# A change to a kernel

A Trainium2 kernel in Tile. Each change is traced through the code before it is run; then its result is given, and at the end why.

## The inputs

From the reference program:

~~~python
D_MODEL = 1024
BATCH = 1
SEQ = 256
DEPTH = 1
POOL_WINDOWS = (2, 4, 8, 16)
POOL_GROUPS = len(POOL_WINDOWS)
POOL_WIDTH = D_MODEL // 2
POOL_GROUP_DIM = POOL_WIDTH // POOL_GROUPS
ATTN_HEADS = 8
HEAD_DIM = 64
ATTN_WIDTH = ATTN_HEADS * HEAD_DIM
MOBA_BLOCK = 256
MOBA_TOPK = 3
MOBA_Q_CHUNK = 64
ROPE_THETA = 500000.0
ROT_DIM = HEAD_DIM // 4
N_BRANCHES = 2
IN_PROJ_WIDTH = POOL_WIDTH + 3 * ATTN_WIDTH + N_BRANCHES * D_MODEL
PEER_HEADS = 8
PEER_NKEYS = 128
PEER_EXPERTS = PEER_NKEYS * PEER_NKEYS
PEER_QDIM = 256
PEER_HALF = PEER_QDIM // 2
PEER_TOPK = 16
PEER_TOKEN_CHUNK = 128
EPS = 1e-6
NEG = -1e30
CHUNK = 64
N_HEADS_A = 8
N_HEADS_B = 8
D_A = N_HEADS_A * HEAD_DIM
D_B = N_HEADS_B * HEAD_DIM
D_MIX = D_A + D_B
N_LEFT_CHUNKS = 8
BAND_CHUNKS = N_LEFT_CHUNKS + 1
REL_CLIP = 128
Q_BLOCK = 128
D_FF = 2816
CONV_WIDTH = 3
LN_EPS = 1e-5
DEEPNORM_ALPHA = (2.0 * DEPTH) ** 0.25
DEEPNORM_BETA = (8.0 * DEPTH) ** -0.25
PROJ_COLS = 3 * D_A + N_HEADS_A + 3 * D_B
def setup_inputs(seed=0):
    out = dict(first_inputs(seed))
    for name, value in second_inputs(seed + 1).items():
        if name != "x":
            out[name + "_2"] = value
    return out
def setup_inputs(seed=0):
    import zlib
    import numpy as np
    out = dict(_drawn_inputs(seed))
    spreads = {}
    factors = {'b_ada': 4.549,
     'norm_mix_g': 8.0,
     'pool_scale': 3.049,
     'norm_ffn_g': 18.483,
     'norm_final_g': 2.731,
     'b_forget_2': 37.784,
     'rel_bias_2': 3.541,
     'ln1_b_2': 2.828,
     'conv_b_2': 6.493,
     'ln2_b_2': 2.839}
    for name, (base, spread) in spreads.items():
        noise = np.random.default_rng([zlib.crc32(name.encode()), seed]).standard_normal(out[name].shape)
        drawn = base * np.exp(spread * noise) if base else spread * noise
        out[name] = __import__('jax').numpy.asarray(drawn.astype(out[name].dtype))
    for name, factor in factors.items():
        out[name] = (out[name] * factor).astype(out[name].dtype)
    return out
~~~

## The kernel

This version passes the check below. Parts that the changes do not touch are left out, as marked.

~~~python
from contextlib import ExitStack
import concourse.bass as bass
import concourse.tile as tile
from concourse import mybir
from concourse._compat import with_exitstack
F32 = mybir.dt.float32
F32R = mybir.dt.float32r
I32 = mybir.dt.int32
U32 = mybir.dt.uint32
AF = mybir.ActivationFunctionType
OP = mybir.AluOpType
AX = mybir.AxisListType
T, D = 256, 1024
KC = D // 128
NKEY = 128
NH, K = 8, 16
BIG = 1e30
EPS = 1e-6
LN_EPS = 1e-5
ALPHA = 2.0 ** 0.25
D_FF = 2816
FC = D_FF // 128
class Weights:
    def __init__(self, nc, pool, blocks, raw_ahead, split_ahead):
        self.nc, self.pool, self.blocks = nc, pool, blocks
        self.raw_ahead, self.split_ahead = raw_ahead, split_ahead
        self.raw, self.parts, self.ring, self.n_raw, self.n_split = {}, {}, set(), 0, 0
        self.limit, self.queue = len(blocks), nc.sync
    def _tile(self, i, tag, dt, bufs):
        a, b = self.blocks[i][1]
        t = self.pool.tile([128, 1056], dt, tag=tag, name=tag, bufs=bufs)
        return t[:, :a * b].rearrange("p (a b) -> p a b", a=a)
    def _split(self, i):
        raw = self.raw[i]
        if not self.blocks[i][2]:
            self.parts[i] = raw
            return
        hi = self._tile(i, "hi", F32R, self.split_ahead)
        lo = self._tile(i, "lo", F32R, self.split_ahead)
        self.nc.scalar.copy(hi, raw)
        self.nc.vector.tensor_tensor(lo, raw, hi.bitcast(F32), op=OP.subtract)
        self.parts[i] = (hi, lo)
        self.ring.discard(i)
    def place(self, i, t):
        a, b = self.blocks[i][1]
        self.raw[i] = t[:, :a * b].rearrange("p (a b) -> p a b", a=a)
        self.queue.dma_start(self.raw[i], self.blocks[i][0])
    def prefetch(self, upto=None):
        upto = min(len(self.blocks) if upto is None else upto, self.limit)
        while self.n_raw < upto and (self.n_raw in self.raw or len(self.ring) < self.raw_ahead):
            i = self.n_raw
            if i not in self.raw:
                self.raw[i] = self._tile(i, "raw", F32, self.raw_ahead)
                self.queue.dma_start(self.raw[i], self.blocks[i][0])
                self.ring.add(i)
            self.n_raw += 1
    def ensure(self, first, upto):
        self.ring = {i for i in self.ring if i >= first}
        self.prefetch()
        while self.n_split < min(upto, self.n_raw):
            self._split(self.n_split)
            self.n_split += 1
            self.prefetch()
    def get(self, i, ahead=None):
        self.ensure(i, i + (ahead or self.split_ahead))
        return self.parts.pop(i)
class Steps:
    def __init__(self, *gens):
        self.gens = list(gens)
    def run(self, n=1):
        for _ in range(n):
            while self.gens:
                try:
                    next(self.gens[0])
                    break
                except StopIteration:
                    self.gens.pop(0)
    def drain(self):
        while self.gens:
            self.run()
@with_exitstack
def fused_blocks_kernel(ctx: ExitStack, tc: tile.TileContext, a, out: bass.AP):
    nc = tc.nc
    ctx.enter_context(tc.manual_schedule())
    const = ctx.enter_context(tc.tile_pool(name="const", bufs=1))
    big = ctx.enter_context(tc.tile_pool(name="big", bufs=1))
    wpool = ctx.enter_context(tc.tile_pool(name="wpool", bufs=1))
    ps = ctx.enter_context(tc.tile_pool(name="ps", bufs=1, space=bass.MemoryType.PSUM))
    def slot(tag, name, dt=F32):
        return big.tile([128, 2048], dt, tag=tag, name=name)
    def slot3(tag, name, a_, dt=F32):
        return slot(tag, name, dt).rearrange("p (a b) -> p a b", a=a_)
    def mm_tile(name="mm"):
        return ps.tile([128, 512], F32, tag="mm", name=name, bufs=2)
    def aux_tile(name="aux"):
        return ps.tile([128, 512], F32, tag="aux", name=name, bufs=2)
    def mm3(o, lh, ll, rh, rl, first, last):
        nc.tensor.matmul(o, lh, rh, start=first, stop=False)
        nc.tensor.matmul(o, lh, rl, start=False, stop=False)
        nc.tensor.matmul(o, ll, rh, start=False, stop=last)
    def split(hi, lo, src):
        nc.scalar.copy(hi, src)
        nc.vector.tensor_tensor(lo, src, hi.bitcast(F32), op=OP.subtract)
    blocks, W = [], {}
    def block(src, shape, do_split=True):
        blocks.append((src, shape, do_split))
        return len(blocks) - 1
    def cols(key, w, c0, n):
        src = w[:, c0:c0 + n].rearrange("(k p) f -> p k f", p=128)
        W[key] = [block(src[:, k:k + 4], (4, n)) for k in range(0, w.shape[0] // 128, 4)]
    def add_dot(n):
        W["dot", n] = block(a["w_ada_t"][n * 128:(n + 1) * 128].rearrange("p (o f) -> p o f", o=1), (1, 1024), False)
    def add_ada(g, kc, half):
        c0 = g * 2048 + half * 1024
        W["ada", g, kc, half] = block(a["w_ada"][0][kc * 128:(kc + 1) * 128, c0:c0 + 1024]
                                      .rearrange("p (o f) -> p o f", o=2), (2, 512), False)
    def in_block(j, g):
        src = a["w_in"][0][g * 512:(g + 1) * 512, j * 256:(j + 1) * 256].rearrange("(k p) f -> p k f", p=128)
        W.setdefault(("in", j), []).append(block(src, (4, 256)))
    FIRST = (2, 3, 4, 5)
    for g in range(2):
        for kc in range(4 * g, 4 * g + 4):
# ... lines 123 to 131 left out
    for j in range(4):
        for key, name in (("bp", "w_branch_pool"), ("ba", "w_branch_attn")):
            cols((key, j), a[name][0], j * 256, 256)
            add_ada(*later.pop(0))
    for j in range(4):
        cols(("out", j), a["w_out"][0], j * 256, 256)
    for j in range(8):
        cols(("wq", j), a["peer_wq"][0], j * 256, 256)
    in2_order = [1544, 2056, 2568, 1800, 2312, 2824, 256, 768, 1280, 0, 512, 1024]
    for c0 in in2_order:
        cols(("in2", c0), a["w_in_2"][0], c0, 264 if c0 == 1280 else 256)
    w_out2 = a["w_out_2"][0].rearrange("(k p) f -> p k f", p=128)
    for g in (1, 0):
        for j in range(4):
            W["out2", g, j] = block(w_out2[:, 4 * g:4 * g + 4, j * 256:(j + 1) * 256], (4, 256))
    w_up, w_down = a["w_up_2"][0], a["w_down_2"][0]
    for j in range(FC // 2 + 1):
        if j < FC // 2:
            cols(("up", j, 0), w_up, j * 256, 256)
            cols(("up", j, 1), w_up, D_FF + j * 256, 256)
        if j > 0:
            for kc in (2 * j - 2, 2 * j - 1):
                W["down", kc] = block(w_down[kc * 128:(kc + 1) * 128].rearrange("p (o f) -> p o f", o=1), (1, 1024))
    ws = Weights(nc, wpool, blocks, 7, 4)
    side, ada_side = [Steps()], [Steps()]
    def ends(outs, i, kc, n):
        return kc == 0 and i == 0, kc == n - 1 and i == len(outs) - 1
    def token_major(key, acts, outs, steps=(1, 1), shared=True):
        n = len(W[key]) * 4
        for g, i in enumerate(W[key]):
            w = ws.get(i)
            for t, o in enumerate(outs):
                ts = slice(t * 128, (t + 1) * 128)
                for k in range(4):
                    kc = 4 * g + k
                    h, l = acts(kc)
                    mm3(o, h[:, ts], l[:, ts], w[0][:, k, :], w[1][:, k, :], *(ends(outs, t, kc, n) if shared else (kc == 0, kc == n - 1)))
            ada_side[0].run()
            side[0].run(steps[g])
    def feature_major(key, acts, outs, steps=(1, 1)):
        n = len(W[key]) * 4
        for g, i in enumerate(W[key]):
            w = ws.get(i)
            for f, o in enumerate(outs):
                fs = slice(f * 128, (f + 1) * 128)
                for k in range(4):
                    kc = 4 * g + k
                    h, l = acts(kc)
                    mm3(o, w[0][:, k, fs], w[1][:, k, fs], h, l, *ends(outs, f, kc, n))
            ada_side[0].run()
            side[0].run(steps[g])
    def parts(hi, lo):
        return lambda kc: (hi[:, kc, :], lo[:, kc, :])
    def halves(o):
        return [o[:, 0:256], o[:, 256:512]]
    def pair3(o):
        return o.rearrange("p (c t) -> p c t", c=2)
    c_col = const.tile([128, 2, KC], F32, name="c_col")
    nc.sync.dma_start(c_col[:, 0], a["c_t"])
    ada_buf = slot3("A", "ada_buf", 2)
    c_all, ada_out = ada_buf[:, 0], ada_buf[:, 1]
    nc.sync.dma_start(c_all, a["c"].to_broadcast([128, D]))
    xT = slot3("B", "xT", KC)
    nc.sync.dma_start(xT, a["x_t"])
    vcol = const.tile([128, 76], F32, name="vcol")
    nc.sync.dma_start(vcol, a["cols1"])
    ws.prefetch(6)
    ident = const.tile([128, 128], F32, name="ident")
    nc.scalar.dma_start(ident, a["ident"])
    es = ExitStack()
    tmp = es.enter_context(tc.tile_pool(name="tmp1", bufs=2))
    pp = es.enter_context(tc.tile_pool(name="pp1", bufs=1, space=bass.MemoryType.PSUM))
    ones = const.tile([128, 128], F32, name="ones")
    nc.vector.memset(ones, 1.0)
    eps_t = const.tile([128, 2], F32, name="eps_t")
# ... lines 207 to 211 left out
    G_MIX, P_SCALE, G_FFN, G_FIN = 48, 56, 60, 68
    modc = const.tile([128, 48], F32, name="modc")
    def square_sums(o, sq, dcs):
        for dc in dcs:
            for t in range(2):
                nc.tensor.matmul(o[:, t:t + 1], sq[:, dc, t * 128:(t + 1) * 128], ones[:, 0:1],
                                 start=dc == 0 and t == 0, stop=dc == KC - 1 and t == 1)
    def rstd_rows(o, rstd):
        nc.scalar.activation(rstd, o[:, 0:2], AF.Sqrt, bias=eps_t[:, 0:1], scale=1.0 / D)
        nc.vector.reciprocal(rstd, rstd)
        rows = o[:, 128:384]
        for t in range(2):
            nc.tensor.matmul(rows[:, t * 128:(t + 1) * 128], rstd[:, t:t + 1].to_broadcast([128, 128]), ident,
                             start=t == 0, stop=t == 1)
        return rows
    def softmax(tmp, neg):
        mn = tmp.tile([128, 2], F32, tag="mn", name="mn")
        sm = tmp.tile([128, 2], F32, tag="sm", name="sm")
        p = tmp.tile([128, 384], F32, tag="p", name="p", bufs=3)
# ... lines 231 to 240 left out
    def attention(pp, tmp, qT, kT, v, logits, y_hi, y_lo, heads=range(8)):
        p, pts, yp = {}, {}, {}
        for i in range(8 + 3):
            if 0 <= i - 2 < 8:
                h = heads[i - 2]
                pt = pp.tile([128, 384], F32, tag="s", name="pt", bufs=2)
                for n in range(3):
                    nc.tensor.transpose(pt[:, n * 128:(n + 1) * 128], p[h][:, n * 128:(n + 1) * 128], ident)
                pts[h] = tmp.tile([128, 384], F32, tag="pts", name="pts")
                nc.scalar.copy(pts[h], pt)
            if 0 <= i - 3 < 8:
                h = heads[i - 3]
                c, b = h // 2, 64 * (h % 2)
                if b == 0:
                    yp[c] = pp.tile([128, 256], F32, tag="y", name="yp", bufs=1)
# ... lines 256 to 262 left out
            if i < 8:
                h = heads[i]
                c, b = h // 2, 64 * (h % 2)
                sc = pp.tile([128, 384], F32, tag="s", name="sc", bufs=2)
# ... lines 267 to 272 left out
                neg = tmp.tile([128, 384], F32, tag="neg", name="neg")
# ... lines 274 to 277 left out
    rstd = const.tile([128, 2], F32, name="rstd")
    nc.scalar.activation(sq, xT, AF.Square)
    xn = slot3("F", "xn", KC)
    def mod_dot(n):
        w = ws.get(W["dot", n], 1)
        nc.vector.scalar_tensor_tensor(ada_out, w[:, 0], 1.0, c_all, op0=OP.mult, op1=OP.mult, accum_out=modc[:, n:n + 1])
    mod_row = {}
    def modulation():
        for g in (1, 2):
            mp = pp.tile([128, 512], F32, tag="o", name="mp")
            for kc in range(KC):
                for half in range(2):
# ... lines 290 to 294 left out
                    if (kc, half) == (KC - 1, 1):
                        mod_row[g] = tmp.tile([128, 512], F32, tag="modrow", name="modrow", bufs=1)
# ... lines 297 to 300 left out
    def mod_columns(g):
        mt = aux_tile("mt")
        for b in range(4):
            nc.tensor.transpose(mt[:, b * 128:(b + 1) * 128], mod_row[g][:, b * 128:(b + 1) * 128], ident)
        v = mt.rearrange("p (b j r) -> p j b r", b=4, j=4)[:, :, :, 0]
        s = slice(16 * g, 16 * g + 16)
        nc.vector.tensor_tensor(modc[:, s].rearrange("p (j b) -> p j b", j=4), v,
                                vcol[:, s].rearrange("p (j b) -> p j b", j=4), op=OP.add)
    A1 = const.tile([128, KC], F32, name="A1")
    def subtract(lo, full, hi):
        nc.vector.tensor_tensor(lo, full, hi.bitcast(F32), op=OP.subtract)
    def affine_split(his, los, fulls, srcs, scales, biases, between=None):
        last = None
        for hi, lo, f, src, scale, bias in zip(his, los, fulls, srcs, scales, biases):
            nc.scalar.activation(hi, src, AF.Identity, bias=bias, scale=scale)
            nc.vector.tensor_scalar(f, src, scale, bias, op0=OP.mult, op1=OP.add)
            if last:
                subtract(*last)
            last = (lo, f, hi)
            if between:
                next(between, None)
        subtract(*last)
    def blocks_of(t):
        return [t[:, kc, :] for kc in range(KC)]
    def columns(t, c0=0):
        return [t[:, c0 + kc:c0 + kc + 1] for kc in range(KC)]
    hh, hl = slot3("C", "hh", KC, F32R), slot3("D", "hl", KC, F32R)
    full = (tmp.tile([128, 256], F32, tag="mtmp", name="mtmp", bufs=3) for _ in range(KC))
# ... lines 329 to 333 left out
    qk_ps = [mm_tile(), mm_tile()] + [pp.tile([128, 512], F32, tag=tag, name="qk_ps") for tag in ("o", "y")]
    raws = {}
    def rope(j):
        rp = aux_tile("rp")
        nc.tensor.matmul(rp, rot, raws[j], start=True, stop=True)
        t = tmp.tile([128, 2, 256], F32, tag="rtmp", name="rtmp")
        nc.vector.tensor_tensor(t, pair3(rp), cs[:, 1:2, :].to_broadcast([128, 2, 256]), op=OP.mult)
        dst = qk[:, 2 * (j - 2):2 * (j - 2) + 2, :]
        nc.vector.tensor_tensor(dst, pair3(raws[j]), cs[:, 0:1, :].to_broadcast([128, 2, 256]), op=OP.mult)
        nc.vector.tensor_tensor(dst, dst, t, op=OP.add)
    for g in range(2):
        ks = slice(4 * g, 4 * g + 4)
        for kc in range(4 * g, 4 * g + 4):
# ... lines 347 to 360 left out
        if g == 0:
            rot = tmp.tile([128, 128], F32, name="rot", bufs=1)
            nc.scalar.dma_start(rot, a["rot"])
            cs = tmp.tile([128, 2, 256], F32, name="cs", bufs=1)
            nc.scalar.dma_start(cs, a["rope"])
        for j, o in zip(FIRST, qk_ps):
# ... lines 367 to 372 left out
            if g == 1:
                if j > FIRST[0]:
                    rope(j - 1)
                raws[j] = tmp.tile([128, 512], F32, tag="qraw", name="qraw")
                nc.scalar.activation(raws[j], o, AF.Copy, scale=-0.125 if j < 4 else 1.0)
    rope(FIRST[-1])
    cmask = const.tile([128, 384], F32, name="cmask")
# ... lines 380 to 382 left out
    pw = tmp.tile([128, 4, 128], F32, name="pw", bufs=1)
# ... lines 384 to 387 left out
    c_rep = const.tile([128, KC, 32], F32, name="c_rep")
    nc.vector.tensor_copy(c_rep, c_col[:, 0, :, None].to_broadcast([128, KC, 32]))
    ada_side[0] = Steps(modulation())
    def token_block(j, dst):
        o = mm_tile()
        token_major(("in", j), h_parts, halves(o))
        c0 = (j % 2) * 256
        nc.scalar.copy(dst[:, :, c0:c0 + 256], pair3(o))
    token_block(6, vtok)
    token_block(7, vtok)
    class CausalLogits:
        add = None
        @staticmethod
        def finish(h, neg, sc):
            nc.vector.tensor_tensor(neg, sc, cmask, op=OP.add)
    def two_parts(tag, name):
        t = slot3(tag, name, 8, F32R)
        return t[:, 0:4, :], t[:, 4:8, :]
    yh, yl = two_parts("I", "y_moba")
    poh, pol = two_parts("J", "y_pool")
    def pool_steps():
        df = {}
        for i in range(5):
            if i > 0:
                g = i - 1
                o = aux_tile("pl2")
                nc.tensor.matmul(o[:, :256], pw[:, g, :], df[g], start=True, stop=True)
                m = tmp.tile([128, 256], F32, tag="pm", name="pm")
                nc.scalar.activation(m, o[:, :256], AF.Copy, scale=vcol[:, P_SCALE + g:P_SCALE + g + 1])
                split(poh[:, g, :], pol[:, g, :], m)
            if i < 4:
                gs = slice(i * 128, (i + 1) * 128)
                o = aux_tile("pl")
                nc.tensor.matmul(o[:, 0:256], utok[:, 0, gs], band[:, i, 0:256], start=True, stop=False)
                nc.tensor.matmul(o[:, 128:256], utok[:, 1, gs], band[:, i, 256:384], start=False, stop=True)
                df[i] = tmp.tile([128, 256], F32, tag="df", name="df")
                nc.scalar.copy(df[i], o[:, :256])
            yield
    side[0] = Steps(attention(pp, tmp, qT, kT, vtok, CausalLogits, yh, yl), pool_steps())
    token_block(0, utok)
    token_block(1, utok)
    gate = [slot3("E", "gate_p", KC), slot3("F", "gate_a", KC)]
    for j in range(8, 16):
        o = mm_tile()
        feature_major(("in", j), h_parts, halves(o))
        fc, b = (2 * (j - 8)) % 8, (j - 8) // 4
        if j == 11:
            nc.scalar.activation(gate[0][:, 0:6], gate[0][:, 0:6], AF.Sigmoid)
        nc.scalar.activation(gate[b][:, fc:fc + 2, :], pair3(o), AF.Copy if j < 11 else AF.Sigmoid)
    side[0].drain()
    warm = const.tile([128, 1], F32, name="warm")
    nc.scalar.activation(warm, eps_t[:, 0:1], AF.Sqrt)
    mh, ml = slot3("C", "mh", KC, F32R), slot3("D", "ml", KC, F32R)
    for j in range(4):
        m = []
        for n, (key, y) in enumerate((("bp", parts(poh, pol)), ("ba", parts(yh, yl)))):
            o = mm_tile()
            feature_major((key, j), y, halves(o))
            t = tmp.tile([128, 2, 256], F32, tag=f"m{n}", name=f"m{n}")
            nc.vector.tensor_tensor(t, pair3(o), gate[n][:, 2 * j:2 * j + 2], op=OP.mult)
            m.append(t)
        nc.vector.tensor_tensor(m[0], m[0], m[1], op=OP.add)
        split(mh[:, 2 * j:2 * j + 2, :], ml[:, 2 * j:2 * j + 2, :], m[0])
    mod_columns(2)
    A2 = const.tile([128, KC], F32, name="A2")
    nc.vector.scalar_tensor_tensor(A2, modc[:, 32:40], 1.0, vcol[:, G_FFN:G_FFN + 8], op0=OP.add, op1=OP.mult)
    sq2 = slot3("E", "sq2", KC)
    xa = slot3("A", "xa", KC)
    sq_ps = pp.tile([128, 512], F32, tag="y", name="sq_ps2")
    for j in range(4):
        o = mm_tile()
        feature_major(("out", j), parts(mh, ml), halves(o))
        if j:
            square_sums(sq_ps, sq2, (2 * j - 2, 2 * j - 1))
        for f in range(2):
            dc = 2 * j + f
            nc.vector.scalar_tensor_tensor(xT[:, dc, :], o[:, f * 256:(f + 1) * 256], modc[:, 16 + dc:17 + dc],
                                           xT[:, dc, :], op0=OP.mult, op1=OP.add)
            nc.scalar.activation(sq2[:, dc, :], xT[:, dc, :], AF.Square)
            nc.scalar.activation(xa[:, dc, :], xT[:, dc, :], AF.Copy, scale=A2[:, dc:dc + 1])
    square_sums(sq_ps, sq2, (6, 7))
    rs = rstd_rows(sq_ps, rstd)
    h2h, h2l = slot3("C", "h2h", KC, F32R), slot3("D", "h2l", KC, F32R)
    h2T = slot3("F", "h2T", KC)
    rs_sb = tmp.tile([128, 256], F32, name="rs_sb", bufs=1)
    nc.scalar.copy(rs_sb, rs)
    shift2 = columns(modc, 24)
    def h2_rest(kc):
        nc.vector.scalar_tensor_tensor(h2l[:, kc, :], xa[:, kc, :], shift2[kc], h2h[:, kc, :].bitcast(F32),
                                       op0=OP.add, op1=OP.subtract)
    for kc in (2, 4, 6):
        nc.gpsimd.tensor_tensor(xa[:, kc, :], xa[:, kc, :], rs_sb, op=OP.mult)
    for kc in range(KC):
        if kc not in (2, 4, 6):
            nc.vector.tensor_tensor(xa[:, kc, :], xa[:, kc, :], rs, op=OP.mult)
        nc.scalar.activation(h2h[:, kc, :], xa[:, kc, :], AF.Identity, bias=shift2[kc])
        if kc:
            h2_rest(kc - 1)
    h2_rest(KC - 1)
    for kc in range(KC):
        nc.scalar.activation(h2T[:, kc, :], xa[:, kc, :], AF.Identity, bias=shift2[kc])
    es.close()
    es = ExitStack()
    pp = es.enter_context(tc.tile_pool(name="pp2", bufs=1, space=bass.MemoryType.PSUM))
    kp = es.enter_context(tc.tile_pool(name="kp", bufs=2))
    iota16 = const.tile([128, 16], F32, name="iota16")
    nc.gpsimd.iota(iota16, pattern=[[1, 16]], base=0, channel_multiplier=0, allow_small_or_imprecise_dtypes=True)
    scores, experts, gsm = {}, {}, {}
    def queries(h):
        o = mm_tile()
        for g, i in enumerate(W["wq", h]):
            w = ws.get(i)
            for f in range(2):
                fs = slice(f * 128, (f + 1) * 128)
                for k in range(4):
                    kc = 4 * g + k
                    mm3(o[:, f * 256:(f + 1) * 256], w[0][:, k, fs], w[1][:, k, fs], h2h[:, kc, :], h2l[:, kc, :],
                        kc == 0 and f == 0, kc == KC - 1 and f == 1)
            if g == 0:
                yield
        qv = kp.tile([128, 512], F32, tag="qv", name="qv")
        nc.scalar.copy(qv, o)
        yield
        sp = aux_tile("sp")
        for t in range(2):
            for f in range(2):
                nc.tensor.matmul(sp[:, (2 * t + f) * 128:(2 * t + f + 1) * 128],
                                 qv[:, f * 256 + t * 128:f * 256 + t * 128 + 128], keyT[:, 2 * h + f, :],
                                 start=True, stop=True)
        scores[h] = kp.tile([128, 4, 128], F32, tag="scores", name="scores", bufs=8)
        nc.scalar.copy(scores[h], sp.rearrange("p (a b) -> p a b", a=4))
        yield
    def top16(vals, idx, src, scratch):
        nc.vector.max(vals[:, 0:8], src)
        nc.vector.max_index(idx[:, 0:8], vals[:, 0:8], src)
        yield
        nc.vector.match_replace(scratch, vals[:, 0:8], src, -3e38)
        nc.vector.max(vals[:, 8:16], scratch)
        nc.vector.max_index(idx[:, 8:16], vals[:, 8:16], scratch)
        yield
    def topk(t, h):
        s = scores[h][:, 2 * t:2 * t + 2]
        sv = kp.tile([128, 2, K], F32, tag="sv", name="sv")
        si = kp.tile([128, 2, K], U32, tag="si", name="si")
        cv = kp.tile([128, K], F32, tag="cv", name="cv")
        ci = kp.tile([128, K], U32, tag="ci", name="ci")
        scr = kp.tile([128, 256], F32, tag="scr", name="scr", bufs=1)
        for i in range(2):
            yield from top16(sv[:, i], si[:, i], s[:, i], scr[:, :128])
        cand = kp.tile([128, K, K], F32, tag="cand", name="cand", bufs=1)
        nc.vector.tensor_tensor(cand, sv[:, 0, :, None].to_broadcast([128, K, K]),
                                sv[:, 1, None, :].to_broadcast([128, K, K]), op=OP.add)
        flat = cand.rearrange("p a b -> p (a b)")
        sif = kp.tile([128, 2, K], F32, tag="sif", name="sif")
        nc.vector.tensor_copy(sif, si)
        rc = kp.tile([128, 2, K], U32, tag="rc", name="rc")
        rcf = kp.tile([128, 2, K], F32, tag="rcf", name="rcf")
        sel = kp.tile([128, 2, K], F32, tag="sel", name="sel")
        ex = kp.tile([128, K], I32, tag="ex", name="ex", bufs=3)
        experts[t, h] = ex
        def select(k0, n):
            ks = slice(k0, k0 + n)
            nc.vector.tensor_single_scalar(rc[:, 0, ks], ci[:, ks], 4, op=OP.logical_shift_right)
            nc.vector.tensor_single_scalar(rc[:, 1, ks], ci[:, ks], 15, op=OP.bitwise_and)
            nc.vector.tensor_copy(rcf[:, :, ks], rc[:, :, ks])
            yield
            for f in range(2):
                eq = kp.tile([128, K, K], F32, tag="eq", name="eq", bufs=1)
                e = eq[:, 0:n]
                nc.vector.tensor_tensor(e, rcf[:, f, ks, None].to_broadcast([128, n, K]),
                                        iota16[:, None, :].to_broadcast([128, n, K]), op=OP.is_equal)
                nc.vector.tensor_tensor(e, e, sif[:, f, None, :].to_broadcast([128, n, K]), op=OP.mult)
                nc.vector.tensor_reduce(sel[:, f, ks], e, axis=AX.X, op=OP.add)
                yield
            nc.vector.scalar_tensor_tensor(ex[:, ks], sel[:, 0, ks], float(NKEY), sel[:, 1, ks], op0=OP.mult, op1=OP.add)
        best = top16(cv, ci, flat, scr)
        if (t, h) == (0, 0):
            next(best)
            yield from select(0, 8)
            yield
            yield from best
            yield from select(8, 8)
        else:
            yield from best
            yield from select(0, 16)
        ng = kp.tile([128, 1], F32, tag="ng", name="ng")
        nc.vector.tensor_single_scalar(ng, cv[:, 0:1], -1.0, op=OP.mult)
        g = kp.tile([128, K], F32, tag="g", name="g", bufs=3)
        sm = kp.tile([128, 1], F32, tag="gs", name="gs")
        nc.scalar.activation(g, cv, AF.Exp, bias=ng, accum_out=sm)
        nc.vector.reciprocal(sm, sm)
        nc.vector.tensor_scalar(g, g, sm, None, op0=OP.mult)
        gsm[t, h] = g
        yield
    def token_rows(o, src, t, c0, n):
        for i in range(n):
            nc.tensor.transpose(o[:, i * 128:(i + 1) * 128], src[:, c0 + i, t * 128:(t + 1) * 128], ident)
    tags = {"u": ["E", "H", "I"], "v": ["J", "G", "A"]}
    tables = {"u": a["peer_u"][0], "v": a["peer_v"][0]}
    counts, rows = {"u": 0, "v": 0}, {}
    def gather(kind, unit, k):
        if k % 2 == 0:
            rows[kind] = slot3(tags[kind][counts[kind] % 3], kind + "rows", 2)
            counts[kind] += 1
        g = rows[kind][:, k % 2, :]
        nc.gpsimd.indirect_dma_start(out=g, out_offset=None, in_=tables[kind],
                                     in_offset=bass.IndirectOffsetOnAxis(ap=experts[unit][:, k:k + 1], axis=0))
        return g
    gates = slot3("K", "gates", 2)
    gate2, gfin = gates[:, 0], gates[:, 1]
    st = const.tile([128, 4], F32, name="st")
    def finish_tile(t, acc):
        y = slot3("F", "y_peer", 2)
        for n in range(2):
            s = slice(n * 512, (n + 1) * 512)
            x1 = aux_tile()
            token_rows(x1, xT, t, 4 * n, 4)
            nc.vector.tensor_tensor(y[:, 0, s], acc[:, s], gate2[:, s], op=OP.mult)
            nc.vector.tensor_tensor(y[:, 1, s], y[:, 0, s], x1, op=OP.add)
            nc.scalar.activation(y[:, 0, s], y[:, 1, s], AF.Square, accum_out=st[:, n:n + 1])
        nc.vector.tensor_tensor(st[:, 2:3], st[:, 0:1], st[:, 1:2], op=OP.add)
        nc.scalar.activation(st[:, 3:4], st[:, 2:3], AF.Sqrt, bias=eps_t[:, 0:1], scale=1.0 / D)
        nc.vector.reciprocal(st[:, 3:4], st[:, 3:4])
        for n in range(2):
            s = slice(n * 512, (n + 1) * 512)
            nc.vector.scalar_tensor_tensor(xin[:, t, s], y[:, 1, s], st[:, 3:4], gfin[:, s], op0=OP.mult, op1=OP.mult)
            o = aux_tile()
            for i in range(4):
                nc.tensor.transpose(o[:, i * 128:(i + 1) * 128], xin[:, t, (4 * n + i) * 128:(4 * n + i + 1) * 128], ident)
            o4 = o.rearrange("p (a b) -> p a b", a=4)
            hi, lo = (p[:, 4 * n:4 * n + 4, t * 128:(t + 1) * 128] for p in (xh, xl))
            split(hi, lo, o4)
    Steps(queries(0)).drain()
    h2rows = pp.tile([128, 1024], F32, tag="h2", name="h2rows")
    token_rows(h2rows, h2T, 0, 0, KC)
    next_topk = Steps(topk(0, 0), topk(0, 1))
    next_topk.run(8)
    dot = kp.tile([128, 1024], F32, tag="dot", name="dot", bufs=1)
    more_queries = Steps(queries(1))
    units = [(t, h) for t in range(2) for h in range(NH)]
    HK = K // 2
    runs = [(unit, half) for unit in units for half in range(2)]
    wgts = {}
    act = None
    for n, run in enumerate(runs + [None]):
        prev = runs[n - 1] if n else None
        if run:
            unit, half = run
            after = units[n // 2 + 1] if n // 2 + 1 < len(units) else None
            if half == 0:
                act = kp.tile([128, K], F32, tag="act", name="act")
                if after and n:
                    next_topk = Steps(topk(*after))
                if n // 2 + 2 < NH:
                    more_queries.gens.append(queries(n // 2 + 2))
            if run == ((1, 0), 0):
                h2rows = pp.tile([128, 1024], F32, tag="h2", name="h2rows")
                token_rows(h2rows, h2T, 1, 0, KC)
        if n == 12:
            xin = slot3("L", "xin", 2)
            nc.sync.dma_start(gfin, a["norm_final_g"][None, :].to_broadcast([128, D]))
            for c in range(0, KC, 4):
                o = aux_tile()
                for i in range(4):
                    nc.tensor.transpose(o[:, i * 128:(i + 1) * 128],
                                        modc[:, 40 + c + i:41 + c + i].to_broadcast([128, 128]), ident)
                nc.scalar.copy(gate2[:, c * 128:(c + 4) * 128], o)
        if prev and prev[0][1] == 0 and prev[1] == 0:
            acc = pp.tile([128, 1024], F32, tag="acc", name="acc")
        for k in range(HK):
            if run:
                u = gather("u", unit, half * HK + k)
            if prev:
                v = gather("v", prev[0], prev[1] * HK + k)
            if run:
                nc.vector.scalar_tensor_tensor(dot, u, 1.0, h2rows, op0=OP.mult, op1=OP.mult,
                                               accum_out=act[:, half * HK + k:half * HK + k + 1])
            if n == 0 and k < 3:
                more_queries.run()
            elif k in (3, 6):
                more_queries.run()
            next_topk.run(2 if n == 1 else 1)
            if prev:
                dg = kp.tile([128, 128], F32, tag="dg", name="dg", bufs=3)
                nc.scalar.activation(dg, ident, AF.Copy, scale=wgts[prev][:, k:k + 1])
                for c in range(2):
                    s = slice(c * 512, (c + 1) * 512)
                    nc.tensor.matmul(acc[:, s], dg, v[:, s], start=prev == ((prev[0][0], 0), 0) and k == 0,
                                     stop=prev == ((prev[0][0], NH - 1), 1) and k == HK - 1)
        if run:
            if half == 1:
                next_topk.drain()
            w = kp.tile([128, HK], F32, tag="wgt", name="wgt")
            ks = slice(half * HK, (half + 1) * HK)
            nc.scalar.activation(w, act[:, ks], AF.Gelu)
            nc.vector.tensor_tensor(w, w, gsm[unit][:, ks], op=OP.mult)
            wgts[run] = w
        if n == len(runs) - 1:
            nc.scalar.activation(warm, eps_t[:, 0:1], AF.Sqrt)
        if prev and prev[0][1] == NH - 1 and prev[1] == 1:
            if prev[0][0] == 0:
                xh, xl = slot3("C", "xh", KC, F32R), slot3("D", "xl", KC, F32R)
            finish_tile(prev[0][0], acc)
    es.close()
    es = ExitStack()
    pp = es.enter_context(tc.tile_pool(name="pp3", bufs=1, space=bass.MemoryType.PSUM))
    fp = es.enter_context(tc.tile_pool(name="fp", bufs=2))
    def to_features(src, hi, lo, scale, bias):
        tiles = [mm_tile(), aux_tile(), mm_tile(), aux_tile()]
        for kc in range(KC):
            for t in range(2):
                nc.tensor.transpose(tiles[kc // 2][:, (kc % 2) * 256 + t * 128:(kc % 2) * 256 + (t + 1) * 128],
                                    src[:, t, kc * 128:(kc + 1) * 128], ident)
        full = (fp.tile([128, 256], F32, tag="feat", name="feat", bufs=3) for _ in range(KC))
        affine_split(blocks_of(hi), blocks_of(lo), full, [o for t in tiles for o in halves(t)], columns(scale),
                     columns(bias))
    biases = [slot(tag, "bias")[:, :1536].rearrange("p (h s) -> p h s", h=4) for tag in "AF"]
    for i in range(2):
        nc.sync.dma_start(biases[i], a["bias"][:, 4 * i:4 * i + 4])
    tri = fp.tile([128, 128], F32, name="tri", bufs=1)
    nc.sync.dma_start(tri, a["tri"])
    bfg = fp.tile([128, 8], F32, name="bfg", bufs=1)
    nc.sync.dma_start(bfg, a["b_forget_2"].to_broadcast([128, 8]))
    col2 = const.tile([128, 192], F32, name="col2")
    nc.sync.dma_start(col2, a["cols2"])
    ccol = col2[:, 0:176].rearrange("p (a b) -> p a b", a=4)
    g_ln, b_ln = col2[:, 176:184], col2[:, 184:192]
    qka = slot3("E", "qka", 8)
    qkb = slot3("G", "qkb", 8)
    vab = slot3("H", "vab", 4)
    va, vb = vab[:, 0:2], vab[:, 2:4]
    yah, yal = two_parts("I", "y_fox")
    ybh, ybl = two_parts("J", "y_band")
    ftok = fp.tile([128, 2, 8], F32, name="ftok", bufs=1)
    lf = fp.tile([128, 2, 8], F32, name="lf", bufs=1)
    ncum = fp.tile([128, 2, 8], F32, name="ncum", bufs=1)
    x_parts = parts(xh, xl)
    def features2(c0, dst, scale, steps=(0, 0)):
        o = mm_tile()
        feature_major(("in2", c0), x_parts, halves(o), steps)
        nc.scalar.activation(dst, pair3(o), AF.Copy, scale=scale)
    def tokens2(c0, dst, steps=(0, 0)):
        o = mm_tile()
        token_major(("in2", c0), x_parts, halves(o), steps)
        nc.scalar.copy(dst, pair3(o))
    class FoxLogits:
        @staticmethod
        def add(h, o, i):
            l0 = lf[:, 0, h:h + 1].to_broadcast([128, 128])
            if i == 0:
                nc.tensor.matmul(o, l0, tri, start=False, stop=True)
            else:
                l1 = lf[:, 1, h:h + 1].to_broadcast([128, 128])
                nc.tensor.matmul(o[:, 0:128], l0, tri, start=False, stop=False)
                nc.tensor.matmul(o[:, 128:256], l0, ones, start=False, stop=False)
                nc.tensor.matmul(o[:, 128:256], l1, tri, start=False, stop=True)
        @staticmethod
        def finish(h, neg, sc):
            for i, s in enumerate((slice(0, 128), slice(128, 384))):
                nc.vector.scalar_tensor_tensor(neg[:, s], sc[:, s], ncum[:, i, h:h + 1], cmask[:, s],
                                               op0=OP.add, op1=OP.add)
# ... lines 749 to 751 left out
        def finish(h, neg, sc):
            nc.vector.tensor_tensor(neg, sc, biases[h // 4][:, h % 4], op=OP.subtract)
            nc.vector.memset(neg[0:64, 64:128], BIG)
            nc.vector.memset(neg[0:64, 320:384], BIG)
# ... lines 756 to 769 left out
    sp_ = fp.tile([128, 2, 8], F32, name="sp_", bufs=1)
    nc.vector.scalar_tensor_tensor(sp_, ftok, -1.0, ftok, op0=OP.mult, op1=OP.max)
    nc.scalar.activation(sp_, sp_, AF.Exp, scale=-1.0)
    nc.scalar.activation(sp_, sp_, AF.Ln, bias=1.0)
# ... lines 774 to 777 left out
    def cum_steps():
        o = aux_tile()
        nc.tensor.matmul(o[:, 0:8], tri, lf[:, 0], start=True, stop=True)
        nc.tensor.matmul(o[:, 8:16], ones, lf[:, 0], start=True, stop=False)
        nc.tensor.matmul(o[:, 8:16], tri, lf[:, 1], start=False, stop=True)
        nc.scalar.activation(ncum, o[:, 0:16].rearrange("p (t h) -> p t h", t=2), AF.Copy, scale=-1.0)
        yield
# ... lines 785 to 790 left out
    def out2(g, j, y, order=(0, 1, 2, 3)):
        w = ws.get(W["out2", g, j])
        for t in range(2):
            ts = slice(t * 128, (t + 1) * 128)
            for k in order:
                h, l = y(k)
                mm3(mixed[j][:, t * 256:(t + 1) * 256], h[:, ts], l[:, ts], w[0][:, k, :], w[1][:, k, :],
                    g == 1 and k == order[0] and t == 0, g == 0 and k == order[-1] and t == 1)
# ... lines 799 to 806 left out
    def row_stats(fp, bs):
        mv = fp.tile([128, 4], F32, tag="mv", name="mv")
        nc.vector.bn_aggr(mv[:, 0:2], bs.rearrange("p a b -> p (a b)"))
        nc.scalar.activation(mv[:, 2:3], mv[:, 1:2], AF.Sqrt, bias=eps_t[:, 1:2])
        nc.vector.reciprocal(mv[:, 2:3], mv[:, 2:3])
        nc.vector.scalar_tensor_tensor(mv[:, 3:4], mv[:, 0:1], -1.0, mv[:, 2:3], op0=OP.mult, op1=OP.mult)
        return mv
    def gain_bias(x, gb):
        nc.vector.tensor_tensor(x, x, gb[:, 0], op=OP.mult)
        nc.vector.tensor_tensor(x, x, gb[:, 1], op=OP.add)
    r1 = slot3("E", "r1", 2)
    bs = fp.tile([128, 2, 4, 6], F32, name="bs", bufs=1)
# ... lines 819 to 836 left out
    pp = es.enter_context(tc.tile_pool(name="pp4", bufs=1, space=bass.MemoryType.PSUM))
    fp = es.enter_context(tc.tile_pool(name="fp4", bufs=2))
    down = [pp.tile([128, 1024], F32, tag=f"down{t}", name=f"down{t}") for t in range(2)]
    def conv(o, c, tag):
        u = fp.tile([128, 2, 256], F32, tag=tag, name=tag)
        for f in range(2):
            src, dst = o[:, f * 256:(f + 1) * 256], u[:, f, :]
            nc.scalar.activation(dst, src, AF.Identity, bias=ccol[:, 3, c + f:c + f + 1],
                                 scale=ccol[:, 2, c + f:c + f + 1])
            for n in (1, 2):
                nc.vector.scalar_tensor_tensor(dst[:, n:], src[:, :256 - n], ccol[:, 2 - n, c + f:c + f + 1],
                                               dst[:, n:], op0=OP.mult, op1=OP.add)
        return u
    x2_parts = parts(xh2, xl2)
    y = {}
    def down_proj(kc, w, tiles=(0, 1)):
        yh_, yl_ = y[kc // 2]
        for t in tiles:
            ts = slice((kc % 2) * 256 + t * 128, (kc % 2) * 256 + (t + 1) * 128)
            for n in range(2):
                ns = slice(n * 512, (n + 1) * 512)
                mm3(down[t][:, ns], yh_[:, ts], yl_[:, ts], w[0][:, 0, ns], w[1][:, 0, ns], kc == 0, kc == FC - 1)
    for j in range(FC // 2 + 1):
        us = []
        if j < FC // 2:
            for part in range(2):
                o = mm_tile()
                feature_major(("up", j, part), x2_parts, halves(o))
                us.append(conv(o, part * FC + 2 * j, f"u{part}"))
        if j > 0:
            if j < FC // 2:
                for kc in (2 * j - 2, 2 * j - 1):
                    down_proj(kc, ws.get(W["down", kc]))
            else:
                w = [ws.get(W["down", kc]) for kc in (2 * j - 2, 2 * j - 1)]
                for t in range(2):
                    for i in range(2):
                        down_proj(2 * j - 2 + i, w[i], (t,))
        if j < FC // 2:
            nc.scalar.activation(us[1], us[1], AF.Gelu_apprx_tanh)
            nc.vector.tensor_tensor(us[0], us[0], us[1], op=OP.mult)
            y[j] = [fp.tile([128, 512], F32R, tag=n, name=n) for n in ("yh", "yl")]
            split(*y[j], us[0].rearrange("p a b -> p (a b)"))
    o_ap = out[0].rearrange("(t p) d -> p t d", p=128)
    r2 = slot3("E", "r2", 2)
    bs = fp.tile([128, 2, 2, 6], F32, name="bs", bufs=1)
    nc.scalar.activation(warm, eps_t[:, 0:1], AF.Sqrt)
    for t in range(2):
# ... lines 885 to 888 left out
        mv = row_stats(fp, bs[:, t])
        for n in range(2):
            s = slice(n * 512, (n + 1) * 512)
            nc.vector.scalar_tensor_tensor(r2[:, t, s], r2[:, t, s], mv[:, 0:1], lnp[1][:, 0, s],
                                           op0=OP.subtract, op1=OP.mult)
            nc.vector.scalar_tensor_tensor(r2[:, t, s], r2[:, t, s], mv[:, 2:3], lnp[1][:, 1, s],
                                           op0=OP.mult, op1=OP.add)
            nc.sync.dma_start(o_ap[:, t, s], r2[:, t, s])
    es.close()
_NAMES = ["c", "w_ada", "w_in", "pool_w", "w_branch_pool", "w_branch_attn", "w_out", "peer_wq", "peer_u", "peer_v", "norm_final_g", "w_in_2", "b_forget_2", "w_out_2", "ln1_g_2", "ln1_b_2", "w_up_2",
          "w_down_2", "ln2_g_2", "ln2_b_2"]
def _constants(np):
    c = {"ident": np.eye(128, dtype=np.float32)}
    rot = np.zeros((128, 128), np.float32)
    for b in (0, 64):
        for i in range(8):
            rot[b + 8 + i, b + i] = -1.0
            rot[b + i, b + 8 + i] = 1.0
    c["rot"] = rot
    half = 8
    inv = np.float32(500000.0) ** (-np.arange(half, dtype=np.float32) / np.float32(half))
    ang = np.arange(T, dtype=np.float32)[:, None] * inv[None, :].astype(np.float32)
    rope = np.zeros((128, 2, T), np.float32)
    rope[:, 0] = 1.0
    for b in (0, 64):
        for i in range(16):
            rope[b + i, 0] = np.cos(ang[:, i % 8])
            rope[b + i, 1] = np.sin(ang[:, i % 8])
    c["rope"] = rope
    q, k = np.arange(128)[:, None], np.arange(128)[None, :]
    m = np.where(k <= q, 0.0, BIG).astype(np.float32)
    c["cmask"] = np.concatenate([m, np.zeros((128, 128), np.float32), m], axis=1)
    c["tri"] = (q <= k).astype(np.float32)
    band = np.zeros((128, 4, 384), np.float32)
    for g, w in enumerate((2, 4, 8, 16)):
        full = np.zeros((T, T), np.float32)
        for t in range(T):
            lo = max(t + 1 - w, 0)
            full[lo:t + 1, t] = np.float32(1.0) / np.float32(min(t + 1, w))
            full[t, t] -= np.float32(1.0)
        band[:, g, 0:256] = full[0:128]
        band[:, g, 256:384] = full[128:256, 128:256]
    c["band"] = band
    return c
def kernel(**inputs):
    import numpy as np
# ... lines 935 to 937 left out
    from concourse.bass_utils import run_bass_kernel_spmd as _run
    arrays = {n: np.ascontiguousarray(inputs[n]) for n in _NAMES}
    arrays["cols1"] = np.ascontiguousarray(np.concatenate([np.ravel(inputs[n]) for n in (
        "b_ada", "norm_mix_g", "pool_scale", "norm_ffn_g", "norm_final_g")]).reshape(76, 128).T)
    arrays["cols2"] = np.ascontiguousarray(np.concatenate([np.ravel(inputs[n]) for n in (
        "conv_w_2", "conv_b_2", "ln1_g_2", "ln1_b_2")]).reshape(192, 128).T)
    arrays["x_t"] = np.ascontiguousarray(np.asarray(inputs["x"])[0].T.reshape(KC, 128, T).transpose(1, 0, 2))
    arrays["c_t"] = np.ascontiguousarray(np.ravel(inputs["c"]).reshape(KC, 128).T)
# ... lines 946 to 954 left out
    aps = {n: nc.dram_tensor(f"in_{n}_dram", v.shape, _mybir.dt.from_np(v.dtype), kind="ExternalInput").ap()
           for n, v in arrays.items()}
    o = nc.dram_tensor("out_0_dram", (1, T, D), _mybir.dt.from_np(np.dtype("float32")), kind="ExternalOutput").ap()
# ... lines 958 to 962 left out
~~~

## The check

Each version is built for the chip and then run in the instruction-level simulator with its race detector on. The run must end, and the outputs must be finite and agree with the reference within bounds. A version can fail by a data race, a semaphore race, a deadlock, NaN or inf, wrong values, a read of memory that it has not written, or a refusal by the build. The simulator fills memory that was never written with NaN and refuses most reads of bytes that still belong to an earlier tile. Tile gives a tile its slot at its first write; tiles of one tag take their slots in the order in which the code first writes them, while other ready work may be reordered; a deadlock over slots is found when the kernel is built. The race detector takes semaphore waits and drains, with what follows from them, as order. Queue order serves between TensorE's matmuls and transposes, except in the row-tile case below; on another engine it does not order a compute instruction's write after an earlier compute instruction's read, whatever the distance. It also counts as data races, when nothing orders them, two engines on one PSUM bank and 32-partition quadrant, reads included; two matmuls from different row tiles of one tiling mode into one bank and quadrant; and two Pool instructions in which different Q7 cores both read or both write the same 16 partitions, the cores being counted from each operand's start partition. A wait on an engine's compute instruction covers its earlier compute instructions. Most reads of SBUF or PSUM bytes last written under another tensor's name are refused, padding included.

## Change 1, to the kernel above

~~~diff
--- before.py
+++ after.py
@@ -90,8 +90,11 @@
         return big.tile([128, 2048], dt, tag=tag, name=name)
     def slot3(tag, name, a_, dt=F32):
         return slot(tag, name, dt).rearrange("p (a b) -> p a b", a=a_)
-    def mm_tile(name="mm"):
-        return ps.tile([128, 512], F32, tag="mm", name=name, bufs=2)
+    mm_all = ps.tile([128, 1024], F32, name="mm_all")
+    mm_count = [0]
+    def mm_tile():
+        mm_count[0] += 1
+        return mm_all[:, 512 * (mm_count[0] % 2):512 * (mm_count[0] % 2) + 512]
     def aux_tile(name="aux"):
         return ps.tile([128, 512], F32, tag="aux", name=name, bufs=2)
     def mm3(o, lh, ll, rh, rl, first, last):
@@ -153,6 +156,11 @@
             for kc in (2 * j - 2, 2 * j - 1):
                 W["down", kc] = block(w_down[kc * 128:(kc + 1) * 128].rearrange("p (o f) -> p o f", o=1), (1, 1024))
     ws = Weights(nc, wpool, blocks, 7, 4)
+    wq_blocks = [i for j in range(8) for i in W["wq", j]]
+    def place(tag, first):
+        t = slot3(tag, "wq" + tag, 2)
+        for n in range(2):
+            ws.place(wq_blocks[first + n], t[:, n])
     side, ada_side = [Steps()], [Steps()]
     def ends(outs, i, kc, n):
         return kc == 0 and i == 0, kc == n - 1 and i == len(outs) - 1
@@ -437,6 +445,8 @@
     side[0].drain()
     warm = const.tile([128, 1], F32, name="warm")
     nc.scalar.activation(warm, eps_t[:, 0:1], AF.Sqrt)
+    place("G", 7)
+    place("K", 11)
     mh, ml = slot3("C", "mh", KC, F32R), slot3("D", "ml", KC, F32R)
     for j in range(4):
         m = []
@@ -451,6 +461,7 @@
     mod_columns(2)
     A2 = const.tile([128, KC], F32, name="A2")
     nc.vector.scalar_tensor_tensor(A2, modc[:, 32:40], 1.0, vcol[:, G_FFN:G_FFN + 8], op0=OP.add, op1=OP.mult)
+    place("J", 9)
     sq2 = slot3("E", "sq2", KC)
     xa = slot3("A", "xa", KC)
     sq_ps = pp.tile([128, 512], F32, tag="y", name="sq_ps2")
@@ -484,8 +495,6 @@
         if kc:
             h2_rest(kc - 1)
     h2_rest(KC - 1)
-    for kc in range(KC):
-        nc.scalar.activation(h2T[:, kc, :], xa[:, kc, :], AF.Identity, bias=shift2[kc])
     es.close()
     es = ExitStack()
     pp = es.enter_context(tc.tile_pool(name="pp2", bufs=1, space=bass.MemoryType.PSUM))
@@ -496,7 +505,7 @@
     def queries(h):
         o = mm_tile()
         for g, i in enumerate(W["wq", h]):
-            w = ws.get(i)
+            w = ws.get(i, 2 if h == 0 else None)
             for f in range(2):
                 fs = slice(f * 128, (f + 1) * 128)
                 for k in range(4):
@@ -582,7 +591,7 @@
     def token_rows(o, src, t, c0, n):
         for i in range(n):
             nc.tensor.transpose(o[:, i * 128:(i + 1) * 128], src[:, c0 + i, t * 128:(t + 1) * 128], ident)
-    tags = {"u": ["E", "H", "I"], "v": ["J", "G", "A"]}
+    tags = {"u": ["E", "H", "I"], "v": ["A", "J", "G"]}
     tables = {"u": a["peer_u"][0], "v": a["peer_v"][0]}
     counts, rows = {"u": 0, "v": 0}, {}
     def gather(kind, unit, k):
@@ -593,8 +602,6 @@
         nc.gpsimd.indirect_dma_start(out=g, out_offset=None, in_=tables[kind],
                                      in_offset=bass.IndirectOffsetOnAxis(ap=experts[unit][:, k:k + 1], axis=0))
         return g
-    gates = slot3("K", "gates", 2)
-    gate2, gfin = gates[:, 0], gates[:, 1]
     st = const.tile([128, 4], F32, name="st")
     def finish_tile(t, acc):
         y = slot3("F", "y_peer", 2)
@@ -611,19 +618,24 @@
         for n in range(2):
             s = slice(n * 512, (n + 1) * 512)
             nc.vector.scalar_tensor_tensor(xin[:, t, s], y[:, 1, s], st[:, 3:4], gfin[:, s], op0=OP.mult, op1=OP.mult)
+        for n in range(2):
             o = aux_tile()
             for i in range(4):
                 nc.tensor.transpose(o[:, i * 128:(i + 1) * 128], xin[:, t, (4 * n + i) * 128:(4 * n + i + 1) * 128], ident)
             o4 = o.rearrange("p (a b) -> p a b", a=4)
             hi, lo = (p[:, 4 * n:4 * n + 4, t * 128:(t + 1) * 128] for p in (xh, xl))
             split(hi, lo, o4)
+    first_in2 = W["in2", in2_order[0]][0]
+    ws.limit = first_in2 + 2
     Steps(queries(0)).drain()
+    for kc in range(KC):
+        nc.scalar.activation(h2T[:, kc, :], xa[:, kc, :], AF.Identity, bias=shift2[kc])
     h2rows = pp.tile([128, 1024], F32, tag="h2", name="h2rows")
     token_rows(h2rows, h2T, 0, 0, KC)
     next_topk = Steps(topk(0, 0), topk(0, 1))
     next_topk.run(8)
     dot = kp.tile([128, 1024], F32, tag="dot", name="dot", bufs=1)
-    more_queries = Steps(queries(1))
+    more_queries = Steps(*(queries(h) for h in range(1, NH)))
     units = [(t, h) for t in range(2) for h in range(NH)]
     HK = K // 2
     runs = [(unit, half) for unit in units for half in range(2)]
@@ -638,20 +650,21 @@
                 act = kp.tile([128, K], F32, tag="act", name="act")
                 if after and n:
                     next_topk = Steps(topk(*after))
-                if n // 2 + 2 < NH:
-                    more_queries.gens.append(queries(n // 2 + 2))
+            if n == 14:
+                token_rows(mm_all, h2T, 1, 0, KC)
             if run == ((1, 0), 0):
-                h2rows = pp.tile([128, 1024], F32, tag="h2", name="h2rows")
-                token_rows(h2rows, h2T, 1, 0, KC)
+                h2rows = mm_all
         if n == 12:
             xin = slot3("L", "xin", 2)
-            nc.sync.dma_start(gfin, a["norm_final_g"][None, :].to_broadcast([128, D]))
-            for c in range(0, KC, 4):
-                o = aux_tile()
-                for i in range(4):
-                    nc.tensor.transpose(o[:, i * 128:(i + 1) * 128],
-                                        modc[:, 40 + c + i:41 + c + i].to_broadcast([128, 128]), ident)
-                nc.scalar.copy(gate2[:, c * 128:(c + 4) * 128], o)
+            gates = slot3("K", "gates", 2)
+            gate2, gfin = gates[:, 0], gates[:, 1]
+            for dst, src in ((gate2, modc[:, 40:48]), (gfin, vcol[:, G_FIN:G_FIN + 8])):
+                for c in range(0, KC, 4):
+                    o = aux_tile()
+                    for i in range(4):
+                        nc.tensor.transpose(o[:, i * 128:(i + 1) * 128],
+                                            src[:, c + i:c + i + 1].to_broadcast([128, 128]), ident)
+                    nc.scalar.copy(dst[:, c * 128:(c + 4) * 128], o)
         if prev and prev[0][1] == 0 and prev[1] == 0:
             acc = pp.tile([128, 1024], F32, tag="acc", name="acc")
         for k in range(HK):
@@ -662,9 +675,7 @@
             if run:
                 nc.vector.scalar_tensor_tensor(dot, u, 1.0, h2rows, op0=OP.mult, op1=OP.mult,
                                                accum_out=act[:, half * HK + k:half * HK + k + 1])
-            if n == 0 and k < 3:
-                more_queries.run()
-            elif k in (3, 6):
+            if n == 0 and k in (0, 1, 2, 4, 6) or 0 < n < 4 and k % 2 or n >= 4 and k in (3, 6):
                 more_queries.run()
             next_topk.run(2 if n == 1 else 1)
             if prev:
@@ -674,6 +685,10 @@
                     s = slice(c * 512, (c + 1) * 512)
                     nc.tensor.matmul(acc[:, s], dg, v[:, s], start=prev == ((prev[0][0], 0), 0) and k == 0,
                                      stop=prev == ((prev[0][0], NH - 1), 1) and k == HK - 1)
+        if not run:
+            ws.limit, ws.queue = len(blocks), nc.gpsimd
+            ws.prefetch()
+            ws.queue = nc.sync
         if run:
             if half == 1:
                 next_topk.drain()
@@ -895,7 +910,7 @@
                                            op0=OP.mult, op1=OP.add)
             nc.sync.dma_start(o_ap[:, t, s], r2[:, t, s])
     es.close()
-_NAMES = ["c", "w_ada", "w_in", "pool_w", "w_branch_pool", "w_branch_attn", "w_out", "peer_wq", "peer_u", "peer_v", "norm_final_g", "w_in_2", "b_forget_2", "w_out_2", "ln1_g_2", "ln1_b_2", "w_up_2",
+_NAMES = ["c", "w_ada", "w_in", "pool_w", "w_branch_pool", "w_branch_attn", "w_out", "peer_wq", "peer_u", "peer_v", "w_in_2", "b_forget_2", "w_out_2", "ln1_g_2", "ln1_b_2", "w_up_2",
           "w_down_2", "ln2_g_2", "ln2_b_2"]
 def _constants(np):
     c = {"ident": np.eye(128, dtype=np.float32)}
~~~

### Trace

1. The diff, hunk by hunk.
 - `mm_tile`: one tile `mm_all` [128, 1024] F32 (two PSUM banks, never released) replaces the tag `mm` with two buffers. Views alternate by `mm_count`.
 - `place(tag, first)`: a slot tile in `big` holds two wq raw blocks, at `wq_blocks[first]` and `[first+1]`.
 - `place("G", 7)`, `place("K", 11)` come after `side[0].drain()`; `place("J", 9)` comes after the mix loop.
 - The `h2T` activations move behind `Steps(queries(0)).drain()`.
 - `ws.get(i, 2 if h == 0 else None)` alters the split look-ahead of head 0.
 - `tags["v"]` goes from J, G, A to A, J, G.
 - `gates` (tag K) moves to n == 12. `gfin` comes from `vcol` by transposes, and its DMA is gone.
 - `finish_tile` has its last loop cut in two.
 - `ws.limit` is set, then lifted at the last trip, with `ws.queue` on gpsimd for that prefetch.
 - `more_queries` holds heads 1 to 7 at once, with a new run condition.
 - At n == 14 `token_rows(mm_all, ...)` runs; at n == 16 `h2rows = mm_all`.
 - `_NAMES` loses `norm_final_g`.

2. PSUM space and the two halves. `mm_all` is 4096 bytes per partition, two banks, as two `mm` buffers were; each view starts on a bank. The count is unchanged. Reuse of a half is ordered by Tile's tracking within the tile: the reader (`nc.scalar.copy(qv, o)`, for one) comes before the next writer of that bank. Closed.

3. Does `token_rows(mm_all, h2T, 1, ...)` at n == 14 destroy a query still in flight? One `queries` generator yields three times, so it takes three runs; the fourth `next` raises StopIteration and `Steps.run` goes on to the next head in the same run. Seven heads need 21 runs. Trip n = 0 gives 5 (k = 0, 1, 2, 4, 6), n = 1 to 3 give 4 each, so 17; n = 4 and 5 give 2 each, so 21. All heads end at n = 5. No `mm_tile()` call falls between n = 14 and the last read of `h2rows`. Closed.

4. Are scores ready for each `topk`? `next_topk.run(8)` leaves topk(0, 0) with five yields, used at n = 0, k = 0..4; topk(0, 1) starts at k = 5, after head 1 ended at k = 2. At n = 2, nine runs have finished heads 1 to 3, and topk(0, 2) needs head 2. At n = 4, topk(0, 3) needs head 3. Closed.

5. `h2T` and `xa`. `h2T` (tag F) is first written after `queries(0)`, by ScalarE from `xa`, which still holds tag A. `vrows` takes A at n = 1, after those reads. `y_peer` takes F at n == 16, after the n == 14 transposes. Every read has its writer before it.

6. `gates` and `gfin`. `vcol[:, 68:76]` exists (76 columns) and `norm_final_g` is still concatenated into `cols1`. TensorE transposes into `aux`, ScalarE copies to SBUF; both are legal. The DMA removed took with it only its own wait; reads of `gfin` now follow the copies. Closed.

7. Weights bookkeeping. Could `prefetch` have loaded wq 7 or 9 before `place`? Between the gates' last block and wq 7 lie 17 branch/ada blocks, 8 `out` blocks and wq 0..6; look-ahead is at most 4 splits plus 7 raw. For `place("J", 9)` wq 9 lies 17 blocks past the start of `out`, also out of reach. Shapes: (4, 256) is 1024 elements, and `t[:, n]` has 1024. Closed.

8. When do the placed slots become free? A `wq` tile in G, J or K is released after its last reader, `_split` (`nc.scalar.copy(hi, raw)` and the VectorE subtract). `ensure` runs `while self.n_split < min(upto, self.n_raw)` with `upto = i + 4`, so getting wq i splits through wq i+3. Head h gets wq 2h in its first run, wq 2h+1 in its second.
 - n = 0: runs 1 to 3 are head 1; run 4 gets wq 4; run 5 gets wq 5. Splits reach wq 8.
 - n = 1: run 6 (k = 1) finishes head 2 with no get; run 7 (k = 3) gets wq 6, splitting wq 9; run 8 (k = 5) gets wq 7, splitting wq 10; run 9 is at k = 7.
 G (wq 7, 8) is free in program order after n = 0. J (wq 9, 10) is free only after k = 5 of n = 1. K (wq 11, 12) is free long before n = 12.

9. When is each slot wanted? `gather("v", ...)` begins at n = 1, and allocates at even k: k = 0 takes A, k = 2 takes J, k = 4 takes G. So `vrows` in J is first written at n = 1, k = 2, while wq 9 and wq 10 are unsplit until k = 3 and k = 5. The slot holder's last reads lie later in the code than the write that needs the slot.

10. Can the splits run first anyway? The v gather of k = 2 sits on the Pool queue and waits for J. The u gather of k = 3 comes behind it on that same queue. VectorE's `scalar_tensor_tensor(dot, u, ...)` of k = 3 needs that u and stands before the wq 9 subtract of run 7. Pool waits on VectorE's subtracts for wq 9 and 10; VectorE waits on Pool's u gather. The Trainium skill gives VectorE and GpSimd strict FIFO queues, so at run time nothing passes. PE too has the `acc` matmul of k = 2, needing v, ahead of head 3's matmuls, and wq 10's `hi` needs wq 6's buffer, freed by those matmuls. Only reordering while building could lift all this, across several engines, and the kernel enters `tc.manual_schedule()`, which points to the written order. The cycle stands.

11. Remaining places. The last-trip prefetch on gpsimd is a plain DMA there, legal; the raw slots it takes are freed by earlier splits. `finish_tile`'s second loop reads `xin` after both halves are written. Nothing further.

12. Weighing. Races and wrong values close in steps 2 to 7. The one open fault is tag J: its gather at n = 1, k = 2 comes before the splits at k = 3 and k = 5 that free the slot. It does not depend on timing if the written order is kept. The forecast is a deadlock over slots, most likely found at build; what remains for a pass is reordering of the splits ahead of the gather.

Verdict before the run: it deadlocks (chance of passing: 17 in 100).

### Result

The version deadlocked.

~~~text
DeadlockException: Deadlock detected!
Tile vrows_2643 (needed by I-2646, InstDMACopy from kernel.py::602) is waiting for a slot of tag 'J' of pool 'big' (bufs=1); all of that tag's slots are held by wqJ_1935.
If the tiles on a line above must be live at the same time, raise bufs= for their tag or give some of them another tag.
  line 973, in kernel: with _tile.TileContext(nc) as tc:
~~~

## Trying a fix

Steps 8 to 10 found it: vrows_2643 is the gather at n = 1, k = 2, and wqJ_1935 holds wq 9 and 10. G, already free, must come second; J, third at k = 4, then needs run 8 by k = 3, hence one more run in trip 0.

~~~diff
--- before.py
+++ after.py
@@ -592,5 +592,5 @@
         for i in range(n):
             nc.tensor.transpose(o[:, i * 128:(i + 1) * 128], src[:, c0 + i, t * 128:(t + 1) * 128], ident)
-    tags = {"u": ["E", "H", "I"], "v": ["A", "J", "G"]}
+    tags = {"u": ["E", "H", "I"], "v": ["A", "G", "J"]}
     tables = {"u": a["peer_u"][0], "v": a["peer_v"][0]}
     counts, rows = {"u": 0, "v": 0}, {}
@@ -676,5 +676,5 @@
                 nc.vector.scalar_tensor_tensor(dot, u, 1.0, h2rows, op0=OP.mult, op1=OP.mult,
                                                accum_out=act[:, half * HK + k:half * HK + k + 1])
-            if n == 0 and k in (0, 1, 2, 4, 6) or 0 < n < 4 and k % 2 or n >= 4 and k in (3, 6):
+            if n == 0 and k in (0, 1, 2, 4, 6, 7) or 0 < n < 4 and k % 2 or n >= 4 and k in (3, 6):
                 more_queries.run()
             next_topk.run(2 if n == 1 else 1)
~~~

Six runs in trip 0 split through wq 8, so G is free at n = 1, k = 2. Runs 7 and 8, at k = 1 and 3, split wq 9 and 10 before J is written at k = 4. The split of wq 10 reuses wq 6's pair, read in run 7. All 21 runs still end at n = 5, before n = 14. The remaining risk is a later fault that the deadlock hid, such as one in the reuse of mm_all or in left-out lines. Chance of passing: 86 in 100.

The patched version passed the check.

The pass confirms that the patch cures the fault for the check; it was not run on a chip. The whole placement of `wq` blocks stays; one query run moves into trip 0, and G and J swap turns. "G, already free, must come second" is too strong: by count, runs at all eight steps of trip 0 would free J in the change's own order. Neither hunk was tested alone.

## Why change 1 failed

With `bufs=1`, a tag's next tile can have the slot only after the holder's last reads. The splits of wq 9 and 10 are written after the gather that needs J, and the build did not place them ahead of it. Such an order in the code need not deadlock by itself, since the check says that other ready work may be reordered; here the message shows that it did. Before the change all `wq` raw blocks went through the `raw` tag of `wpool`. J's holder ahead of the gathers was `y_pool`, last read in the mix loop, so late splits held up no gather.

On a chip. The build stops while the instructions are being ordered, so no program exists and nothing reaches a chip.

The trace in hindsight. Steps 8 and 9 decided it and hold on a recount. Step 10 rested partly on a guess, that `tc.manual_schedule()` "points to the written order"; the result agrees with it, since the splits were not lifted ahead of the gather, though the message does not say that this call is the reason. The result also settles that the fault is found at build, as step 12 called likely. The trace named no second fault, and the patched version showed none.

To carry over. When a prefetch parks later blocks in a slot that another loop will claim, count the trip and step at which the parked tile's last read is written, and compare it with the first write of the tile that takes the slot next.
